# A change to a kernel

A Trainium2 kernel in raw Bass. Each change is traced through the code before it is run; then its result is given, and at the end why.

## The inputs

From the reference program:

~~~python
D_MODEL = 1024
BATCH = 1
SEQ = 256
DEPTH = 1
DEC_BATCH = 8
DEC_SEQ = 8
PAST_LEN = 1024
PAGE_SIZE = 128
GLA_HEADS = 4
GLA_DK = D_MODEL // 2 // GLA_HEADS
GLA_DV = D_MODEL // GLA_HEADS
GLA_LOWRANK = 16
GLA_GATE_NORM = 16.0
GLA_CHUNK = 16
MOBA_HEADS = 8
MOBA_HD = 64
MOBA_BLOCK = 256
MOBA_TOPK = 3
MOBA_QCHUNK = 16
ROPE_THETA = 10000.0
N_EXPERTS = 32
TOP_K = 4
D_FF = D_MODEL
SWIGLU_LIMIT = 7.0
SWIGLU_ALPHA = 1.702
MOE_BLOCK = 128
EPS = 1e-6
GLA_KW = GLA_HEADS * GLA_DK
GLA_VW = GLA_HEADS * GLA_DV
MOBA_W = MOBA_HEADS * MOBA_HD
IN_SPLITS = (GLA_KW, GLA_KW, GLA_VW, GLA_VW, GLA_LOWRANK, MOBA_W, MOBA_W, MOBA_W, D_MODEL, D_MODEL)
IN_WIDTH = 2 * GLA_KW + 2 * GLA_VW + GLA_LOWRANK + 3 * MOBA_W + 2 * D_MODEL
kernel_name = 'hybrid_gla_moba_moe_decode_step'
_drawn_inputs = setup_inputs
def setup_inputs(seed: int = 0) -> dict:
    key = jax.random.key(seed)
    ks = jax.random.split(key, 32)
    n_pages = PAST_LEN // PAGE_SIZE
    n_used = DEC_BATCH * n_pages
    n_pool = n_used + (n_used + 3) // 4
    def nrm(k, shape, scale):
        return jax.random.normal(k, shape, jnp.float32) * scale
    D = D_MODEL
    return {
        'x_prompt': nrm(ks[0], (BATCH, SEQ, D), 1.0),
        'x_sample': nrm(ks[1], (DEC_BATCH, DEC_SEQ, D), 1.0),
        'cache_k': nrm(ks[2], (DEPTH, n_pool, PAGE_SIZE, MOBA_HEADS, MOBA_HD), 1.0),
        'cache_v': nrm(ks[3], (DEPTH, n_pool, PAGE_SIZE, MOBA_HEADS, MOBA_HD), 1.0),
        'state_gla': nrm(ks[4], (DEPTH, DEC_BATCH, GLA_HEADS, GLA_DK, GLA_DV), 1.0),
        'page_table': jax.random.permutation(ks[5], n_pool)[:n_used].reshape(DEC_BATCH, n_pages).astype(jnp.int32),
        'c_prompt': nrm(ks[6], (BATCH, D), 1.0),
        'c_sample': nrm(ks[7], (DEC_BATCH, D), 1.0),
        'w_ada': nrm(ks[8], (DEPTH, D, 6 * D), D ** -0.5),
        'b_ada': nrm(ks[9], (DEPTH, 6 * D), 0.01),
        'g_norm1': 1.0 + nrm(ks[10], (DEPTH, D), 0.02),
        'w_in': nrm(ks[11], (DEPTH, D, IN_WIDTH), D ** -0.5),
        'w_gla_a2': nrm(ks[12], (DEPTH, GLA_LOWRANK, GLA_KW), GLA_LOWRANK ** -0.5),
        'b_gla_a2': nrm(ks[13], (DEPTH, GLA_KW), 0.1),
        'g_gla_head': 1.0 + nrm(ks[14], (DEPTH, GLA_DV), 0.02),
        'w_proj_gla': nrm(ks[15], (DEPTH, GLA_VW, D), GLA_VW ** -0.5),
        'w_proj_moba': nrm(ks[16], (DEPTH, MOBA_W, D), MOBA_W ** -0.5),
        'w_out': nrm(ks[17], (DEPTH, D, D), D ** -0.5),
        'g_norm2': 1.0 + nrm(ks[18], (DEPTH, D), 0.02),
        'w_router': nrm(ks[19], (DEPTH, D, N_EXPERTS), D ** -0.5),
        'b_router': nrm(ks[20], (DEPTH, N_EXPERTS), 0.01),
        'w_gate_up': nrm(ks[21], (DEPTH, N_EXPERTS, D, 2 * D_FF), D ** -0.5),
        'b_gate_up': nrm(ks[22], (DEPTH, N_EXPERTS, 2 * D_FF), 0.01),
        'w_down': nrm(ks[23], (DEPTH, N_EXPERTS, D_FF, D), D_FF ** -0.5),
        'b_down': nrm(ks[24], (DEPTH, N_EXPERTS, D), 0.01),
        'g_final': 1.0 + nrm(ks[25], (D,), 0.02),
    }
def setup_inputs(seed=0):
    import zlib
    import numpy as np
    out = dict(_drawn_inputs(seed))
    spreads = {}
    factors = {'g_norm1': 2.721,
     'g_gla_head': 3.607,
     'b_gate_up': 38.225,
     'b_down': 55.177,
     'g_final': 7.639,
     'g_norm2': 3.526,
     'b_router': 6.247}
    for name, (base, spread) in spreads.items():
        noise = np.random.default_rng([zlib.crc32(name.encode()), seed]).standard_normal(out[name].shape)
        drawn = base * np.exp(spread * noise) if base else spread * noise
        out[name] = __import__('jax').numpy.asarray(drawn.astype(out[name].dtype))
    for name, factor in factors.items():
        out[name] = (out[name] * factor).astype(out[name].dtype)
    return out
~~~

## The kernel

This version passes the check below. Parts that the changes do not touch are left out, as marked.

~~~python
from contextlib import ExitStack
import concourse.bass as bass
from concourse import mybir
F32 = mybir.dt.float32
I32 = mybir.dt.int32
U32 = mybir.dt.uint32
ACT = mybir.ActivationFunctionType
ALU = mybir.AluOpType
AX = mybir.AxisListType.X
P = 128
D = 1024
KD = D // P
NP_TOK, NB, LS = 256, 8, 8
NS_TOK = NB * LS
T = NP_TOK + NS_TOK
TILES = ((0, 128), (128, 128), (256, 64))
GH, DK, DV = 4, 128, 256
# ... lines 18 to 23 stand in the diff
PAGE, NPAGES = 128, 8
BLOCK = 256
NBLK = PAGE * NPAGES // BLOCK
NEG = -1e30
GATE_NORM = 16.0
LEVELS = (16, 32, 64)
CLAMP = 38.0 * GATE_NORM
EPS = 1e-6
NE, TOPK = 32, 4
BT = 64
NX = 19
NCOL = 52
FREE = 1024
LIMIT, ALPHA = 7.0, 1.702
C_GQ, C_GK, C_GV, C_GR, C_GA = 0, 512, 1024, 2048, 3072
C_MQ, C_MK, C_MV, C_BA, C_BB = 3088, 3600, 4112, 4624, 5648
# ... lines 40 to 53 left out
def constants():
# ... lines 55 to 70 left out
    half = HD // 2
# ... lines 72 to 92 left out
        self.engine, self.sem, self.fixed, self.local, self.loop, self.per = engine, sem, 0, 0, None, 0
# ... lines 94 to 103 left out
def decoder_layer(nc, x_prompt, x_sample, cache_k, cache_v, state_gla, page_table, c_prompt, c_sample,
# ... lines 105 to 107 left out
    with ExitStack() as ctx:
# ... lines 109 to 138 left out
        oTm = part(mem, o + 9472, PAIRS, T)
# ... lines 140 to 143 left out
        mqT = part(mem, o + 13312, PAIRS, T)
        mkT = part(mem, o + 14592, PAIRS, T)
        mv_tok = part(mem, o + 15872, 3, MH * HD)
# ... lines 147 to 153 left out
        raw = part(mem, g0 + 3072, MH * HD)
# ... lines 155 to 157 left out
        rot = part(mem, g0, 2, 3, MH * HD)
# ... lines 159 to 161 left out
        om_tok = part(mem, g0 + 2304, 2, MH * HD)
        kTs = part(mem, g0, PAIRS, PAGE * NPAGES)
# ... lines 164 to 166 left out
        qs = part(mem, g0 + 6336, PAIRS, 32)
# ... lines 168 to 267 left out
        ps = ctx.enter_context(nc.psum_tensor("ps", [P, 8, 512], F32))
# ... lines 269 to 278 left out
        fm_ps, fm_sb, gr_sb, tm_ps, tm_sb = (sem(n) for n in ("fm_ps", "fm_sb", "gr_sb", "tm_ps", "tm_sb"))
        gla_d, gla_a, q128_sb = sem("gla_d"), sem("gla_a"), sem("q128_sb")
        kt_ps, kt_sb, km_sb, qm_sb, att_ps, att_sb, d_ps, s_new, o_part = (
            sem(n) for n in ("kt_ps", "kt_sb", "km_sb", "qm_sb", "att_ps", "att_sb", "d_ps", "s_new", "o_part"))
        o_sq, o_inv, o_norm, ot_ps, ot_sb, s_first = (sem(n) for n in ("o_sq", "o_inv", "o_norm", "ot_ps", "ot_sb", "s_first"))
        ms_ps, ms_max, ms_exp, mt_ps, mt_sb, mo_ps, mo_sb, mot_ps, mot_sb = (
            sem(n) for n in ("ms_ps", "ms_max", "ms_exp", "mt_ps", "mt_sb", "mo_ps", "mo_sb", "mot_ps", "mot_sb"))
# ... lines 286 to 312 left out
        for c, c0 in enumerate((C_GV, C_GV + 512, C_MQ, C_MK, C_MV)):
            w2d[N_TM[c]] = (w_in2, c0)
        for c in range(2):
            w2d[N_GR[c]], w2d[N_BA + c], w2d[N_BA + 2 + c] = (w_in2, C_GR + 512 * c), (w_in2, C_BA + 512 * c), (w_in2, C_BB + 512 * c)
        for n, w, c0 in ((N_PROJ, w_proj_gla, 512), (N_PROJ + 2, w_out, 0), (N_PROJ + 3, w_out, 512)):
            w2d[n] = (w[0], c0)
# ... lines 319 to 351 left out
        def _(sp):
# ... lines 353 to 357 left out
            def load(n):
                if n >= PRE:
                    sp.wait_ge(*used[n - PRE])
                if n in w2d:
                    w, c0 = w2d[n]
                    sp.dma_start(item(n), w[:, c0:c0 + 512].rearrange("(k p) n -> p k n", p=P)).then_inc(land[n % PRE], 16)
# ... lines 364 to 472 left out
        def _(pe):
# ... lines 474 to 492 left out
            def ada(g, q):
                if q == 0 and g:
                    pe.wait_ge(mod_done, g)
                elif q == 0:
                    pe.wait_ge(cT_sb, 1)
                wait_item(pe, N_ADA[g][q])
                w = ring[:, N_ADA[g][q] % PRE, :].rearrange("p (k n) -> p k n", k=2)
                for k in range(2):
                    for j in range(4):
                        last = mm(ps[32 * j:32 * j + 32, 3 if g == 2 else 6, :], scT[:, 2 * q + k, :], w[:, k, 512 * j:512 * j + 512],
                                  start=q == 0 and k == 0, stop=q == 3 and k == 1)
                last.then_inc(ada_ps, 1)
# ... lines 505 to 509 left out
            for q in range(4):
                ada(0, q)
            ada_rows(0)
            def fm_free(n):
                if n >= 3:
                    pe.wait_ge(fm_sb, n - 2)
# ... lines 516 to 534 left out
            pe.wait_ge(fm_sb, 1)
# ... lines 536 to 538 left out
            for c in range(5):
# ... lines 540 to 545 left out
                            last = mm(ps[0:n, 3 + t, :], hT[:, k, t0:t0 + n], item(N_TM[c])[:, k, :], start=k == 0, stop=k == KD - 1)
                            continue
                        for f in range(2):
                            last = mm(ps[64 * f:64 * f + 64, 5, 0:256], hT[:, k, t0:t0 + n], item(N_TM[c])[:, k, 256 * f:256 * f + 256],
                                      start=k == 0, stop=k == KD - 1)
                    last.then_inc(tm_ps, 1)
                    if c == 4 and t == 0:
                        ada_rows(1)
                if c < 4:
                    ada(1, c)
            fm_item(13, N_GR[0])
            fm_item(17, N_GR[1])
            pe.wait_ge(tm_sb, 12)
            for j in range(8):
                which, p = divmod(j, 4)
                fm_free(21 + j)
# ... lines 562 to 568 stand in the diff
                t, h = divmod(u, GH)
                cols = slice(t * P, (t + 1) * P)
                if u == 1:
                    pe.wait_ge(kt_sb, 1)
                elif u > 1:
                    pe.wait_ge(att_sb, u if u >= GH else u - 1)
                for j, (kk, qq) in enumerate(((ekT, eqT), (elT, e0T), (k32, q32), (k64, q64))):
                    last = mm(ps[:, SCORE_BANKS[u], j * P:(j + 1) * P], kk[:, h, cols], qq[:, h, cols], start=True, stop=True)
                last.then_inc(att_ps, 1)
            def o_and_delta(u):
                t, h = divmod(u, GH)
                values = v_tok[:, t, h * DV:(h + 1) * DV]
                pe.wait_ge(att_sb, u + 1)
                if u >= 2:
                    pe.wait_ge(o_norm, u - 1)
                if t:
# ... lines 585 to 588 left out
                pe.wait_ge(kt_sb, 3)
                if u >= 2:
                    pe.wait_ge(s_first, min(u - 1, GH))
                if u > GH + 1:
                    pe.wait_ge(s_new, u - 1 - GH)
                mm(ps[:, u % 2, 0:DV], k_tok[:, t, h * DK:(h + 1) * DK], values, start=True, stop=True).then_inc(d_ps, 1)
            def o_transposes(t):
                n = TILES[t][1]
                pe.wait_ge(o_norm, GH * (t + 1))
                if t:
                    pe.wait_ge(ot_sb, t)
                for m in range(KD):
                    to = ps[:, 7 if m < 4 else 2, (m % 4) * n:(m % 4 + 1) * n]
                    if t < 2:
                        last = tr(to, o_tok[:, m * P:(m + 1) * P])
                    else:
# ... lines 605 to 610 stand in the diff
                        last = tr(ps[:, (2, 7)[t], h * DK:(h + 1) * DK], k128[:, h, t0:t0 + n])
# ... lines 612 to 623 stand in the diff
            def sample_scores(h):
                n, s0 = NS_TOK, slice(NP_TOK, T)
                pe.wait_ge(att_sb, 2 * GH + h)
                mm(ps[0:n, 4, 0:n], ekT[:, h, s0], eqT[:, h, s0], start=True, stop=True).then_inc(att_ps, 1)
            def sample_out(h):
                u = 2 * GH + h
                pe.wait_ge(att_sb, u + 1)
                pe.wait_ge(qm_sb, h + 1)
                pe.wait_ge(o_norm, u - 1)
                for j in range(4):
                    mm(ps[32 * j:32 * j + 32, 5 + u % 2, 0:DV], att_s[:, u % 2, 32 * j:32 * j + 32], v_tok[:, 2, h * DV:(h + 1) * DV],
                       start=True, stop=False)
                for a in range(2):
                    for j in range(4):
                        c = 2 * j + a
                        prior = ring[:, (N_S0 + c // 4) % PRE, ((c % 4) * GH + h) * DV:((c % 4) * GH + h + 1) * DV]
                        last = mm(ps[32 * j:32 * j + 32, 5 + u % 2, 0:DV], qm[:, h % 2, c, :], prior, start=False, stop=a == 1)
                last.then_inc(o_part, 1)
            def sample_deltas(h, a):
                pe.wait_ge(km_sb, h + 1)
                for i in range(4 * a, 4 * a + 4):
                    rows = slice(32 * (i % 4), 32 * (i % 4) + 32)
                    pe.wait_ge(s_new, max(GH, GH + 8 * h + i - 3))
                    if h == 0 and i == 2:
                        pe.wait_ge(ot_sb, 2)
                    mm(ps[:, DELTA_BANKS[i % 4], 0:DV], km[rows, h % 2, a, :], v_tok[rows, 2, h * DV:(h + 1) * DV],
                       start=True, stop=True).then_inc(d_ps, 1)
            def gate_steps(n, bank, k0, k1):
                it, m = N_BA + (n - 29) // 4, (n - 29) % 4
                if k0 == 0:
                    wait_item(pe, it)
                    pe.wait_ge(fm_sb, n if bank == 3 else n - 1)
                    if n == 42:
                        pe.wait_ge(ms_max, MH)
                for k in range(k0, k1):
                    last = mm(ps[:, bank, 0:T], item(it)[:, k, m * P:(m + 1) * P], hT[:, k, :], start=k == 0, stop=k == KD - 1)
                if k1 == KD:
                    last.then_inc(fm_ps, 1)
            sample_scores(0)
            wait_item(pe, N_S0)
            wait_item(pe, N_S0 + 1)
            sample_out(0)
            ada_rows(2)
            o_transposes(1)
            pe.wait_ge(mod_done, 3)
# ... lines 669 to 689 stand in the diff
                    pe.wait_ge(mt_sb, h - 1)
                for j in range(3):
                    last = tr(ps[:, 4 + h % 2, j * P:(j + 1) * P], pexp[:, h % 2, j * P:(j + 1) * P])
                last.then_inc(mt_ps, 1)
            def prompt_values(h):
                pe.wait_ge(mt_sb, h + 1)
                if h >= 2:
                    pe.wait_ge(mo_sb, h - 1)
                bank, hs = 6 + h % 2, slice(h * HD, (h + 1) * HD)
                mm(ps[:, bank, 0:HD], ptp[:, h % 2, 0:P], mv_tok[:, 0, hs], start=True, stop=True)
# ... lines 700 to 723 stand in the diff
                for t in range(2):
                    last = tr(ps[:, 4 + p // 2, (p % 2) * 256 + t * P:(p % 2) * 256 + (t + 1) * P], om_tok[:, t, p * P:(p + 1) * P])
            last.then_inc(mot_ps, 1)
            gate_steps(42, gate_bank(42), 4, KD)
            def probs_copied(n):
                pe.wait_ge(cp_a, n)
                pe.wait_ge(cp_d, n)
            TURN_STEPS = ((0, 0, 8), (1, 0, 8), (2, 0, 4), (2, 4, 8), (3, 0, 4), (3, 4, 8))
            def cache_keys(b, half, par, j0=0, j1=2 * PAIRS):
                nk = N_CACHE + 2 * par
                pe.wait_ge(land[nk % PRE], half * (16 * NPAGES) + landed[nk])
                for jj in range(j0, j1):
                    p, f = divmod(jj, 2)
                    if jj >= 3:
                        pe.wait_ge(kt2_sb, b * 8 + jj - 2)
                    for q in range(4):
                        last = tr(ps[:, jj % 3, q * P:(q + 1) * P], item(nk)[:, 4 * f + q, p * P:(p + 1) * P])
                    last.then_inc(kt2_ps, 1)
            def cache_scores(b):
                pe.wait_ge(kt2_sb, b * 8 + 8)
                pe.wait_ge(q_sb, b + 1)
                for f in range(2):
                    for p in range(PAIRS):
                        mm(ps[32 * p:32 * p + 32, 4 + f, :], qs[:, p, :], kTs[:, p, 512 * f:512 * f + 512], start=True, stop=True)
                for p in range(PAIRS):
                    last = mm(ps[32 * p:32 * p + 32, 6, 0:NS_TOK], qs[:, p, :], mkT[:, p, NP_TOK:T], start=True, stop=True)
# ... lines 750 to 757 left out
            def cache_values(b, half, par):
                nv = N_CACHE + 2 * par + 1
                pe.wait_ge(v_land[par], (half + 1) * (16 * NPAGES))
                for j in range(NPAGES + 1):
                    for p in range(PAIRS):
                        if j < NPAGES:
                            last = mm(ps[32 * p:32 * p + 32, 7, 0:P], pts[:, j, 32 * p:32 * p + 32], item(nv)[:, j, p * P:(p + 1) * P],
                                      start=j == 0, stop=False)
                        else:
                            last = mm(ps[32 * p:32 * p + 32, 7, 0:P], pto[:, 32 * p:32 * p + 32],
                                      mv_tok[:, 2, p * P:(p + 1) * P], start=False, stop=True)
                last.then_inc(co_ps, 1)
            def cache_out(b):
                pe.wait_ge(co_sb, b + 1)
                tr(ps[:, 7, 0:P], osm).then_inc(cot_ps, 1)
            def turn_steps(n, k0, k1):
                if k0 == 0:
# ... lines 775 to 780 stand in the diff
                    last.then_inc(pj_ps, 1)
            def project(n):
                which, m = divmod(n, KD)
                it = N_PROJ + (0 if which == 0 else 1 if which == 1 else 2 + m // 4)
                wait_item(pe, it)
                pe.wait_ge(pj_sb, n - 3)
                kc = PAIRS if which == 1 else KD
                w = ring[:, it % PRE, :].rearrange("p (k n) -> p k n", k=kc)
                src = (oTg, oTm, hT)[which]
                bank = ps[:, n % 4, 0:T]
                c0 = m * P if which == 1 else (m % 4) * P
                for k in range(kc):
                    if n == 16:
                        pe.wait_ge(pj_sb, 9 + k)
                    last = mm(bank, w[:, k, c0:c0 + P], src[:, k, :], start=k == 0, stop=k == kc - 1)
                last.then_inc(pj_ps, 1)
            pe.sem_inc(cot_sb, 1)
            pe.wait_ge(fm_sb, 42)
            cache_keys(0, 0, 0, 0, 4)
            gate_steps(43, gate_bank(43), 0, 4)
            cache_keys(0, 0, 0, 4, 8)
            gate_steps(43, gate_bank(43), 4, KD)
            pe.wait_ge(mot_sb, 2)
            cache_scores(0)
# ... lines 805 to 811 stand in the diff
                cache_keys(b + 1, half + par, 1 - par)
                pe.wait_ge(cot_sb, b)
                cache_values(b - 1, half + par - 1, 1 - par)
                turn_steps(*TURN_STEPS[b - 1])
                cache_probs(b, b * 8 + 16)
                cache_out(b - 1)
            for b in range(1, NB - 1):
                cache_turn(b, b // 2, b % 2)
            cache_scores(NB - 1)
            probs_copied(NB - 1)
            for n in range(4, 7):
                project(n)
            pe.wait_ge(cot_sb, NB - 1)
            cache_values(NB - 2, NB // 2 - 1, 0)
            pe.wait_ge(pj_sb, 7)
            cache_probs(NB - 1, NB * 8)
# ... lines 828 to 850 left out
            def x_rows(t, f, bank):
                t0, n = TILES[t]
                for q in range(4):
                    last = tr(ps[0:n, bank, q * P:(q + 1) * P], xT[:, 4 * f + q, t0:t0 + n])
# ... lines 855 to 886 left out
            for tt in range(3):
                nn, cols = TILES[tt][1], slice(NE * (tt + 1), 4 * NE)
# ... lines 889 to 904 left out
                    last.then_inc(h2t_ps, 1)
            pe.wait_ge(gate_x_sb, 1)
            for f in range(2):
                for q in range(4):
                    last = mm(ps[0:NS_TOK, 6 + f, q * P:(q + 1) * P], gate_x[:, 4 * f + q, :], ident, start=True, stop=True)
                last.then_inc(row_ps, 1)
            def gather(par, n):
                pe.wait_ge(hot_sb, n + 1)
                for t, (_, rows) in enumerate(TILES):
                    for f in range(2):
                        last = mm(ps[64 * f:64 * f + 64, 0, :], hot[par][0:rows, t, :], h2_tok[0:rows, t, 512 * f:512 * f + 512],
                                  start=t == 0, stop=t == 2)
                last.then_inc(xg_ps, 1)
            def tokens_t(n):
                pe.wait_ge(xg_sb, n + 1)
                for j in range(4):
# ... lines 921 to 928 stand in the diff
            def gate_up(n, weights):
                pe.wait_ge(xe_sb, n + 1)
                for s in range(PRE):
                    pe.wait_ge(land[s], weights + land0[s])
                    w = ring[:, s, :].rearrange("p (k n) -> p k n", k=2)
                    for k in range(2):
                        for q in range(4):
                            out = ps[64 * (q % 2):64 * (q % 2) + 64, 2 + q // 2, :]
                            last = mm(out, xeT[:, 2 * (s % 2) + k, s // 2, :], w[:, k, 512 * q:512 * q + 512], start=False, stop=s == 3 and k == 1)
                    last.then_inc(slot_used, 1)
            def act_t(n):
                pe.wait_ge(act_sb, n + 1)
                for c in range(4):
                    last = tr(ps[:, 1, c * P:(c + 1) * P], act_m[:, c:c + 4 * P - 3:4])
                last.then_inc(at_ps, 1)
            def down(n, weights, copied):
# ... lines 945 to 954 left out
            def combine(par, t, bank, done, y=None):
                t0, n = TILES[t]
                y = y_out[par] if y is None else y
                for f in range(2):
                    rows = slice(64 * f, 64 * f + 64)
                    last = mm(ps[0:n, bank + f, :], spread[par][rows, t0:t0 + n], y[rows, :], start=True, stop=True)
                last.then_inc(done, 1)
            def expert(par, n):
                pe.wait_ge(y_sb, n)
                gather(1 - par, n + 1)
                pe.wait_ge(spread_sb, n)
                pe.wait_ge(gated_sb, n * 3 - 1)
                combine(1 - par, 0, 4 + 2 * ((1 - par) % 2), comb_ps)
                act_t(n)
                pe.wait_ge(gated_sb, n * 3)
                combine(1 - par, 1, 4 + 2 * ((2 - par) % 2), comb_ps)
                down(n, (n + 1) * 16, n + 2)
                tokens_t(n + 1)
                pe.wait_ge(gated_sb, n * 3 + 1)
                pe.sem_inc(turns, 1)
                combine(1 - par, 2, 4 + 2 * ((3 - par) % 2), comb_ps)
                gate_up_bias(1 - par)
                gate_up(n + 1, (n + 2) * 16)
# ... lines 978 to 985 stand in the diff
            pe.wait_ge(pair_sb, 1)
            for j in range(3 * TOPK):
                nn = TILES[j // TOPK][1]
                last = mm(ps[0:BT, 7, 0:2 * NCOL], row_oh[0:nn, j, :], pair_oh[0:nn, :, j, :], start=j == 0, stop=j == 3 * TOPK - 1)
            last.then_inc(slots_ps, 1)
            for t, (t0, n) in enumerate(TILES):
                last = tr(ps[:, 6, t0:t0 + n], g_all[0:n, t, :], n)
            last.then_inc(gall_ps, 1)
            pe.wait_ge(slots_sb, 1)
            combine(1, 0, 6, comb_ps)
            act_t(0)
            combine(1, 1, 4, comb_ps)
            down(0, 16, 2)
            tokens_t(1)
            pe.wait_ge(gated_sb, 1)
            combine(1, 2, 6, comb_ps)
            gate_up_bias(1)
# ... lines 1003 to 1021 left out
            with pe.If(n_extra > 0):
                with pe.Fori(0, NX) as i:
                    with pe.If(i < n_extra):
# ... lines 1025 to 1028 left out
                        gate_up_bias(0)
# ... lines 1030 to 1051 left out
        def _(act):
# ... lines 1053 to 1068 left out
            for n in range(13):
                act.wait_ge(fm_ps, n + 1)
                bank = ps[:, n % 3, 0:T]
                if n == 0:
                    a.copy(gaT[0:16, :], bank[0:16, :]).then_inc(fm_sb, 1)
                elif n < 5:
                    a.copy(gqT[:, n - 1, :], bank).then_inc(fm_sb, 1)
                elif n < 9:
                    a.copy(gkT[:, n - 5, :], bank).then_inc(fm_sb, 1)
                else:
                    h = n - 9
                    a.activation(elT[:, h, :], bank, ACT.Identity, bias=vT[:, V_BA2 + h:V_BA2 + h + 1]).then_inc(fm_sb, 1)
            act.wait_ge(gla_d, 1)
            a.activation(eqT, eqT, ACT.Exp).then_inc(act_step, 1)
            act.wait_ge(act_step, 1)
            a.activation(eqT, eqT, ACT.Ln, bias=1.0).then_inc(gla_a, 1)
            act.wait_ge(gla_d, 3)
            a.activation(ekT, eqT, ACT.Exp, scale=-1.0 / GATE_NORM).then_inc(act_step, 1)
            act.wait_ge(act_step, 2)
            a.activation(eqT, eqT, ACT.Exp, scale=1.0 / GATE_NORM).then_inc(act_step, 1)
            a.activation(e0T, bT, ACT.Exp, scale=1.0 / GATE_NORM).then_inc(gla_a, 1)
            act.wait_ge(gla_d, 4)
            a.activation(elT, elT, ACT.Exp, scale=1.0 / GATE_NORM).then_inc(gla_a, 1)
            for n in range(13, 21):
                act.wait_ge(fm_ps, n + 1)
                a.activation(grT[:, n - 13, :], ps[:, n % 3, 0:T], ACT.Sigmoid).then_inc(fm_sb, 1)
            for n in range(21, 29):
                act.wait_ge(fm_ps, n + 1)
                which, p = divmod(n - 21, 4)
# ... lines 1098 to 1104 stand in the diff
            def gate(n):
                act.wait_ge(fm_ps, n + 1)
                m = n - 29
                a.activation((ba_m + bb_m)[m], ps[:, 3 if m < 4 or n >= 42 else n % 2, 0:T], ACT.Sigmoid).then_inc(fm_sb, 1)
            def head_squares(u):
                act.wait_ge(o_part, u + 1)
                a.activation(tmp[:, 0:DV], ps[:, 5 + u % 2, 0:DV], ACT.Square, accum_out=colA[:, u % 2:u % 2 + 1]).then_inc(act_step, 1)
                act.wait_ge(act_step, 4 + u)
                a.activation(colC[:, u % 2:u % 2 + 1], colA[:, u % 2:u % 2 + 1], ACT.Sqrt, scale=1.0 / DV, bias=eps).then_inc(o_sq, 1)
            def head_normed(u):
                t, h = divmod(u, GH)
                act.wait_ge(o_inv, u + 1)
                if t and h == 0:
                    act.wait_ge(ot_ps, t)
                a.activation(o_tok[:, h * DV:(h + 1) * DV], ps[:, 5 + u % 2, 0:DV], ACT.Identity, scale=colB[:, u % 2:u % 2 + 1]).then_inc(o_norm, 1)
            for t in range(3):
                for h in range(GH):
                    u = GH * t + h
                    if 0 < u < 2 * GH:
                        head_normed(u - 1)
                    head_squares(u)
# ... lines 1126 to 1132 stand in the diff
                        head_normed(u)
                    if t == 2:
                        gate(29 + h)
            def probs_t(h):
                act.wait_ge(mt_ps, h + 1)
# ... lines 1138 to 1144 stand in the diff
                    act.wait_ge(mo_sb, h - 1)
                e = pexp[:, h % 2, :]
                x = pin[:, h % 2, :]
                for t, (c0, c1) in enumerate(((0, P), (P, 3 * P))):
# ... lines 1149 to 1158 stand in the diff
                a.copy(oTm[:, 2 * f:2 * f + 2, 0:NP_TOK], ps[:, 4 + f, :].rearrange("p (a b) -> p a b", b=NP_TOK)).then_inc(mot_sb, 1)
            def cache_keys(b):
                for jj in range(8):
                    act.wait_ge(kt2_ps, b * 8 + jj + 1)
                    f = jj % 2
                    a.copy(kTs[:, jj // 2, 512 * f:512 * f + 512], ps[:, jj % 3, :]).then_inc(kt2_sb, 1)
            def cache_exp(b):
                act.wait_ge(cs_max, b + 1)
                for j in range(NBLK + 1):
                    c0, c1 = (BLOCK * j, BLOCK * (j + 1)) if j < NBLK else (PAGE * NPAGES, PAGE * NPAGES + NS_TOK)
                    src = ps[:, 4 + j // 2, (j % 2) * BLOCK:(j % 2 + 1) * BLOCK] if j < NBLK else tmp[:, 0:NS_TOK]
                    last = a.activation(pex[:, c0:c1], src, ACT.Exp, scale=HD ** -0.5, bias=colB[:, j:j + 1], accum_out=colC[:, j:j + 1])
                last.then_inc(cs_exp, 1)
                act.wait_ge(cp_ps, b + 1)
                a.copy(pts[:, 0:4, :], ps[:, 0, :].rearrange("p (a b) -> p a b", b=P))
                a.copy(pto[0:NS_TOK, :], ps[0:NS_TOK, 2, 0:P]).then_inc(cp_a, 1)
            gate(42)
            cache_keys(0)
            gate(43)
            cache_keys(1)
            cache_exp(0)
            gate(44)
# ... lines 1181 to 1191 left out
            def x_rows(i, t, f, bank):
                n = TILES[t][1]
                row_copied(i, x_res[0:n, t, 512 * f:512 * f + 512], ps[0:n, bank, :])
# ... lines 1195 to 1238 left out
            for f in range(2):
                rows = slice(64 * f, 64 * f + 64)
                last = a.copy(gate_y[rows, :], gate_p[rows, 512 * f:512 * f + 512])
# ... lines 1242 to 1269 left out
        def _(dve):
# ... lines 1271 to 1340 left out
            def decay(step):
                if step == 0:
                    dve.wait_ge(fm_sb, 13)
# ... lines 1344 to 1382 left out
            for n in range(15):
                c, t = divmod(n, 3)
                rows = TILES[t][1]
                dve.wait_ge(tm_ps, n + 1)
                bank = ps[0:rows, 3 + t, :]
                if t == 2:
                    to = v_tok[0:rows, 2, 512 * c:512 * c + 512] if c < 2 else raw[0:rows, :] if c < 4 else mv_tok[0:rows, 2, :]
# ... lines 1390 to 1393 left out
                    if c in (2, 3):
                        link(last)
                        bank = raw[0:rows, :]
                    else:
                        last.then_inc(tm_sb, 1)
                elif c < 2:
                    v.tensor_copy(v_tok[0:rows, t, 512 * c:512 * c + 512], bank).then_inc(tm_sb, 1)
                elif c == 4:
                    v.tensor_copy(mv_tok[0:rows, t, :], bank).then_inc(tm_sb, 1)
                if 2 <= c < 4:
                    x = bank.rearrange("p (h a d) -> p h a d", a=2, d=HD // 2)
                    r = rot[0:rows, c - 2, t, :].rearrange("p (h a d) -> p h a d", a=2, d=HD // 2)
                    cos = const("cos")[0:rows, None, 32 * t:32 * t + 32].to_broadcast([rows, MH, 32])
                    sin = const("sin")[0:rows, None, 32 * t:32 * t + 32].to_broadcast([rows, MH, 32])
                    s = tmp[0:rows, 0:256].rearrange("p (h d) -> p h d", d=32)
# ... lines 1409 to 1419 left out
            for m in range(8):
                dve.wait_ge(fm_sb, 14 + m)
                v.tensor_tensor(grT[:, m, :], ps[:, (13 + m) % 3, 0:T], grT[:, m, :], ALU.mult).then_inc(gr_sb, 1)
            dve.wait_ge(fm_sb, 29)
# ... lines 1424 to 1435 left out
                dve.wait_ge(s_first, h + 1)
                dve.wait_ge(o_part, u + 1)
                v.scalar_tensor_tensor(state[:, h, :], state[:, h, :], e128[:, h, t:t + 1], ps[:, u % 2, 0:DV], ALU.mult, ALU.add).then_inc(s_new, 1)
            def inverse(u):
                dve.wait_ge(o_sq, u + 1)
                if u >= 2:
                    dve.wait_ge(o_norm, u - 1)
                v.reciprocal(colB[:, u % 2:u % 2 + 1], colC[:, u % 2:u % 2 + 1]).then_inc(o_inv, 1)
            def gated(t):
                t0, n = TILES[t]
                dve.wait_ge(ot_ps, t + 1)
                for f in range(2):
                    for j in range(2):
                        src = ps[:, 2 if f else 7, 0:4 * n].rearrange("p (h j n) -> p j h n", j=2, n=n)[:, j]
                        gr = grT[:, 4 * f:4 * f + 4, t0:t0 + n].rearrange("p (h j) n -> p j h n", j=2)[:, j]
                        to = oTg[:, 4 * f:4 * f + 4, t0:t0 + n].rearrange("p (h j) n -> p j h n", j=2)[:, j]
# ... lines 1452 to 1458 stand in the diff
                if h >= 2:
                    dve.wait_ge(o_part, 2 * GH + h - 1)
                    dve.wait_ge(d_ps, 2 * GH + 8 * (h - 1))
                else:
                    dve.wait_ge(att_ps, 2 * GH)
                    dve.wait_ge(kt_sb, 1)
                q = e0T[:, h, NP_TOK:T].rearrange("p (j a l) -> p j a l", a=2, l=LS)
                for a in range(2):
                    to = qm[:, h % 2].rearrange("p (j a) n -> p j a n", a=2)[:, :, a, LS * a:LS * a + LS]
                    last = v.tensor_copy(to, q[:, :, a, :])
                last.then_inc(qm_sb, 1)
                v.tensor_tensor(km[:, h % 2], ks_tok[h][:, None, :].to_broadcast([P, 2, DK]),
                                const("rows_s")[:, :, None].to_broadcast([P, 2, DK]), ALU.mult).then_inc(km_sb, 1)
            def sample_masked(h):
                n, u = NS_TOK, 2 * GH + h
                if h >= 2:
# ... lines 1475 to 1498 left out
                for i, c in enumerate(DELTAS):
                    if i == 4:
                        if h + 1 < GH:
                            sample_masks(h + 1)
                        inverse(u)
                    dve.wait_ge(d_ps, 2 * GH + 8 * h + i + 1)
                    dve.wait_ge(o_part, u + 1)
                    s0 = ring[:, (N_S0 + c // 4) % PRE, ((c % 4) * GH + h) * DV:((c % 4) * GH + h + 1) * DV]
                    v.scalar_tensor_tensor(s0, s0, edec[:, h, 16 + c:17 + c], ps[:, DELTA_BANKS[i % 4], 0:DV], ALU.mult, ALU.add).then_inc(s_new, 1)
            gated(2)
            dve.wait_ge(gs_out, 16)
            def prompt_out(h):
                dve.wait_ge(mo_ps, h + 1)
                link(v.reciprocal(colD[:, 2 * (h % 2):2 * (h % 2) + 2], colC[:, 2 * (h % 2):2 * (h % 2) + 2]))
                for t in range(2):
                    last = v.tensor_scalar(om_tok[:, t, h * HD:(h + 1) * HD], ps[:, 6 + h % 2, t * HD:(t + 1) * HD],
# ... lines 1515 to 1523 stand in the diff
                if h == 0:
                    dve.wait_ge(cst2_in, 16)
                link(v.tensor_tensor(x, ps[:, 2 + h % 2, 0:384], const("causal"), ALU.add))
                v.tensor_reduce(colA[:, 0:1], x[:, 0:P], AX, ALU.max)
                link(v.tensor_reduce(colA[:, 1:2], x[:, P:3 * P], AX, ALU.max))
                v.tensor_scalar(colB[:, 2 * (h % 2):2 * (h % 2) + 2], colA[:, 0:2], -HD ** -0.5, None, ALU.mult).then_inc(ms_max, 1)
            prompt_out(MH - 2)
            prompt_out(MH - 1)
            dve.wait_ge(mot_sb, 2)
            v.memset(pto[NS_TOK:P, :], 0.0)
            link(v.memset(qs, 0.0))
            def queries(b):
                for hh in range(2):
                    rows = slice(64 * hh, 64 * hh + 64)
                    last = v.tensor_copy(qs[rows, :, 8 * hh:8 * hh + 8], mqT[rows, :, bass.ds(b * LS + NP_TOK, LS)])
                last.then_inc(q_sb, 1)
            def cache_max(b):
# ... lines 1541 to 1560 left out
                link(v.tensor_scalar(colB[:, 4:5], colD[:, 5:6], -HD ** -0.5, None, ALU.mult))
# ... lines 1562 to 1571 left out
            def cache_out(b):
                dve.wait_ge(cot_ps, b + 1)
                for hh in range(2):
                    rows = slice(64 * hh, 64 * hh + 64)
                    src = ps[rows, 7, 0:P].rearrange("p (a r) -> p a r", r=32)[:, :, 8 * hh:8 * hh + 8]
                    last = v.tensor_copy(oTm[rows, :, bass.ds(b * LS + NP_TOK, LS)], src)
                last.then_inc(cot_sb, 1)
            def projected(n):
                which, m = divmod(n, KD)
                dve.wait_ge(pj_ps, n + 1)
                bank = ps[:, 3, 0:T] if n < 4 else ps[:, n % 4, 0:T]
                if which == 0:
                    v.tensor_tensor(ba_m[m], bank, ba_m[m], ALU.mult).then_inc(pj_sb, 1)
                elif which == 1:
                    link(v.tensor_tensor(bbT[:, m, :], bank, bbT[:, m, :], ALU.mult))
                    v.tensor_tensor(hT[:, m, :], ba_m[m], bbT[:, m, :], ALU.add).then_inc(pj_sb, 1)
                else:
                    v.scalar_tensor_tensor(xT[:, m, 0:NP_TOK], bank[:, 0:NP_TOK], modT[:, 2, m, 0:1], xT[:, m, 0:NP_TOK], ALU.mult, ALU.add)
                    w = tmp[:, 0:NS_TOK].rearrange("p (b l) -> p b l", l=LS)
                    link(v.tensor_tensor(w, bank[:, NP_TOK:T].rearrange("p (b l) -> p b l", l=LS),
# ... lines 1592 to 1668 left out
            def token_slots(par, n):
                for t, (_, rows) in enumerate(TILES):
                    v.tensor_scalar(hot[par][0:rows, t, :], const("iota")[0:rows, :], 1.0, slot1[0:rows, t, bass.ds(n, 1)], ALU.add, ALU.is_equal)
# ... lines 1672 to 1710 left out
            for t0, t1, n in ((0, 2, P), (2, 3, NS_TOK)):
                js = slice(TOPK * t0, TOPK * t1)
# ... lines 1713 to 1745 left out
            def summed(t, bank):
                n = TILES[t][1]
                g = (gate_s if t == 2 else gate_p)[0:n, :]
                return (v.tensor_tensor(y_gated[0:n, :].rearrange("p (f d) -> p f d", f=2), ps[0:n, bank:bank + 2, :],
                                        g.rearrange("p (f d) -> p f d", f=2), ALU.mult),
                        lambda: v.tensor_tensor(x_res[0:n, t, :], x_res[0:n, t, :], y_gated[0:n, :], ALU.add))
            def add_rows(t, bank, tiles):
                dve.wait_ge(comb_ps, tiles + 1)
                dve.wait_ge(sum_sb, tiles)
                first, second = summed(t, bank)
# ... lines 1756 to 1761 left out
            for half in range(2):
                rows = slice(BT * half, BT * half + BT)
                v.tensor_scalar(tok_f[rows, :], ps[0:BT, 7, 0:NCOL], float(FREE), None, ALU.add)
                v.tensor_copy(gate_sl[rows, :], ps[0:BT, 7, NCOL:2 * NCOL])
# ... lines 1766 to 1878 left out
~~~

## The check

Each version is built for the chip and then run in the instruction-level simulator with its race detector on. The run must end, and the outputs must be finite and agree with the reference within bounds. A version can fail by a data race, a semaphore race, a deadlock, NaN or inf, wrong values, a read of memory that it has not written, or a refusal by the build. The simulator fills memory that was never written with NaN and refuses most reads of bytes that still belong to an earlier tile.

## Change 1, to the kernel above

~~~diff
--- before.py
+++ after.py
@@ -18,6 +18,7 @@
 CH = 16
 DELTAS = [4 * (j % 2) + 2 * (j // 2) + i for i in range(2) for j in range(4)]
 DELTA_BANKS = (0, 1, 2, 7)
+ADA_UNITS = (2, 4, 5, 6)
 SCORE_BANKS = (4, 2, 4, 2, 4, 4, 4, 4)
 MH, HD = 8, 64
 PAIRS = MH // 2
@@ -562,7 +563,6 @@
                 for t, (t0, n) in enumerate(TILES):
                     last = tr(ps[:, (21 + j) % 3, t0:t0 + n], rot[0:n, which, t, p * P:(p + 1) * P], n)
                 last.then_inc(fm_ps, 1)
-            pe.wait_ge(fm_sb, 29)
             pe.wait_ge(gla_d, 5)
             pe.wait_ge(tm_sb, 15)
             def att_scores(u):
@@ -605,6 +605,7 @@
                         last = mm(to, o_tok[:, m * P:(m + 1) * P], ident.rearrange("p (q i) -> p q i", i=32)[:, :, 0:16], start=True, stop=True)
                 last.then_inc(ot_ps, 1)
             att_scores(0)
+            pe.wait_ge(fm_sb, 29)
             for t, (t0, n) in enumerate(TILES):
                 for h in range(GH):
                     if t < 2:
@@ -612,12 +613,12 @@
                     else:
                         for f in range(2):
                             last = mm(ps[64 * f:64 * f + 64, 3, h * DK:(h + 1) * DK], elT[:, h, t0:t0 + n], ident, start=True, stop=True)
-            last.then_inc(kt_ps, 1)
+                last.then_inc(kt_ps, 1)
             for u in range(2 * GH):
                 if u + 1 < 2 * GH:
                     att_scores(u + 1)
-                if u >= GH:
-                    ada(2, u - GH)
+                if u in ADA_UNITS:
+                    ada(2, ADA_UNITS.index(u))
                 o_and_delta(u)
                 if u == GH:
                     o_transposes(0)
@@ -669,21 +670,27 @@
             for h in range(GH):
                 if h + 1 < GH:
                     sample_scores(h + 1)
-                sample_deltas(h, 0)
+                if h:
+                    sample_deltas(h, 0)
                 gate_steps(29 + h, 3, 0, 4)
-                sample_deltas(h, 1)
+                sample_deltas(h, 1 if h else 0)
                 gate_steps(29 + h, 3, 4, 8)
+                if h == 0:
+                    sample_deltas(h, 1)
                 if h + 1 < GH:
                     sample_out(h + 1)
             def gate_bank(n):
                 return n % 2 if n < 42 else 3
-            def prompt_scores(h):
-                p, q0 = h // 2, HD * (h % 2)
-                if h >= 2:
-                    pe.wait_ge(ms_max, h - 1)
-                bank = 2 + h % 2
-                mm(ps[:, bank, 0:128], mqT[q0:q0 + HD, p, 0:128], mkT[q0:q0 + HD, p, 0:128], start=True, stop=True)
-                mm(ps[:, bank, 128:384], mqT[q0:q0 + HD, p, 128:256], mkT[q0:q0 + HD, p, 0:256], start=True, stop=True).then_inc(ms_ps, 1)
+            def prompt_scores(p):
+                if p:
+                    pe.wait_ge(ms_max, 2 * p)
+                else:
+                    pe.wait_ge(fm_sb, 33)
+                for c0, c1, n in ((0, 128, 128), (128, 256, 256)):
+                    for hh in range(2):
+                        rows = slice(HD * hh, HD * hh + HD)
+                        last = mm(ps[:, 2 + hh, c0:c0 + n], mqT[rows, p, c0:c1], mkT[rows, p, 0:n], start=True, stop=True)
+                last.then_inc(ms_ps, 1)
             def prompt_probs(h):
                 pe.wait_ge(ms_exp, h + 1)
                 if h >= 2:
@@ -700,24 +707,27 @@
                 mm(ps[:, bank, HD:2 * HD], ptp[:, h % 2, P:2 * P], mv_tok[:, 0, hs], start=True, stop=False)
                 mm(ps[:, bank, HD:2 * HD], ptp[:, h % 2, 2 * P:3 * P], mv_tok[:, 1, hs], start=False, stop=True).then_inc(mo_ps, 1)
             pe.wait_ge(s_new, 9 * GH)
-            for h in range(MH):
-                n = 33 + h
-                gate_steps(n, gate_bank(n), 0, 3)
-                if h == 0:
+            for p in range(PAIRS):
+                n = 33 + 2 * p
+                gate_steps(n, gate_bank(n), 0, 4)
+                if p == 0:
                     o_transposes(2)
-                    gate_steps(n, gate_bank(n), 3, 6)
+                    gate_steps(n, gate_bank(n), 4, 6)
                     pe.wait_ge(ot_sb, 3)
-                if h >= 2:
-                    prompt_values(h - 2)
-                prompt_scores(h)
-                gate_steps(n, gate_bank(n), 3 if h else 6, KD)
-                if h:
-                    prompt_probs(h - 1)
+                else:
+                    prompt_values(2 * p - 2)
+                    gate_steps(n, gate_bank(n), 4, 6)
+                    prompt_values(2 * p - 1)
+                prompt_scores(p)
+                gate_steps(n, gate_bank(n), 6, KD)
+                gate_steps(n + 1, gate_bank(n + 1), 0, 6)
+                prompt_probs(2 * p)
+                gate_steps(n + 1, gate_bank(n + 1), 6, KD)
+                prompt_probs(2 * p + 1)
+            gate_steps(41, gate_bank(41), 0, 4)
             prompt_values(MH - 2)
-            gate_steps(41, gate_bank(41), 0, 4)
-            prompt_probs(MH - 1)
+            prompt_values(MH - 1)
             gate_steps(41, gate_bank(41), 4, KD)
-            prompt_values(MH - 1)
             gate_steps(42, gate_bank(42), 0, 4)
             pe.wait_ge(mo_sb, MH)
             for p in range(PAIRS):
@@ -775,6 +785,8 @@
                     pe.wait_ge(aux_in, 16)
                     if n:
                         pe.wait_ge(pj_sb, n)
+                    else:
+                        pe.wait_ge(fm_sb, 45)
                 for k in range(k0, k1):
                     last = mm(ps[:, 3, 0:T], aux[:, k, n * P:n * P + P], oTg[:, k, :], start=k == 0, stop=k == KD - 1)
                 if k1 == KD:
@@ -805,7 +817,6 @@
             cache_keys(1, 0, 1)
             gate_steps(44, gate_bank(44), 0, KD)
             cache_probs(0, 16)
-            pe.wait_ge(fm_sb, 45)
             def cache_turn(b, half, par):
                 cache_scores(b)
                 probs_copied(b)
@@ -921,8 +932,8 @@
                     c0 = 2 * P * (j // 2) + j % 2
                     last = tr(ps[:, 1, j * P:(j + 1) * P], x_in[:, c0:c0 + 2 * P - 1:2])
                 last.then_inc(xe_ps, 1)
-            def gate_up_bias(par):
-                for q in range(4):
+            def gate_up_bias(par, quarters=range(4)):
+                for q in quarters:
                     rows = slice(32 * (q // 2), 32 * (q // 2) + 32)
                     mm(ps[64 * (q % 2):64 * (q % 2) + 64, 2 + q // 2, :], sel_e[rows, par:par + 1].to_broadcast([32, BT]),
                        b_gu[rows, 512 * (q % 2):512 * (q % 2) + 512], start=True, stop=False)
@@ -978,8 +989,9 @@
             pe.wait_ge(bias_in, 64)
             pe.wait_ge(h2t_sb, 6)
             gather(0, 0)
-            gate_up_bias(0)
+            gate_up_bias(0, (0, 1))
             tokens_t(0)
+            gate_up_bias(0, (2, 3))
             gate_up(0, 16)
             gather(1, 1)
             pe.wait_ge(row_sb, 10)
@@ -1098,7 +1110,9 @@
                 a.copy((mqT, mkT)[which][:, p, :], ps[:, n % 3, 0:T]).then_inc(fm_sb, 1)
             act.wait_ge(kt_ps, 1)
             a.copy(k_tok[:, 0, :], ps[:, 2, :]).then_inc(kt_sb, 1)
+            act.wait_ge(kt_ps, 2)
             a.copy(k_tok[:, 1, :], ps[:, 7, :]).then_inc(kt_sb, 1)
+            act.wait_ge(kt_ps, 3)
             for h in range(0, GH, 2):
                 last = a.copy(late[:, 7168 - 640 * h:7168 - 640 * h + 2 * DK], ps[:, 3, h * DK:(h + 2) * DK])
             last.then_inc(kt_sb, 1)
@@ -1126,7 +1140,7 @@
                     if t == 0:
                         act.wait_ge(d_ps, u + 1)
                         a.copy(state[:, h, :], ps[:, u % 2, 0:DV]).then_inc(s_first, 1)
-                    if u == 2 * GH - 1:
+                    if u == ADA_UNITS[-1] + 1:
                         act.wait_ge(ada_ps, 12)
                         a.copy(mod_sb, ps[:, 3, :]).then_inc(mod_rows, 1)
                     if u >= 2 * GH - 1:
@@ -1138,7 +1152,7 @@
                 if h >= 2:
                     act.wait_ge(mo_ps, h - 1)
                 a.copy(ptp[:, h % 2, :], ps[:, 4 + h % 2, 0:384]).then_inc(mt_sb, 1)
-            for h in range(MH):
+            def prompt_exp(h):
                 act.wait_ge(ms_max, h + 1)
                 if h >= 2:
                     act.wait_ge(mt_ps, h - 1)
@@ -1149,10 +1163,13 @@
                     last = a.activation(e[:, c0:c1], x[:, c0:c1], ACT.Exp, scale=HD ** -0.5, bias=colB[:, 2 * (h % 2) + t:2 * (h % 2) + t + 1],
                                         accum_out=colC[:, 2 * (h % 2) + t:2 * (h % 2) + t + 1])
                 last.then_inc(ms_exp, 1)
-                gate(33 + h)
-                if h:
-                    probs_t(h - 1)
-            probs_t(MH - 1)
+            for p in range(PAIRS):
+                gate(33 + 2 * p)
+                prompt_exp(2 * p)
+                prompt_exp(2 * p + 1)
+                probs_t(2 * p)
+                gate(34 + 2 * p)
+                probs_t(2 * p + 1)
             gate(41)
             act.wait_ge(mot_ps, 1)
             for f in range(2):
@@ -1452,7 +1469,7 @@
                         last = v.scalar_tensor_tensor(to, src, vT[:, V_GH + j:V_GH + j + 1], gr, ALU.mult, ALU.mult)
                 last.then_inc(ot_sb, 1)
             masked(0)
-            dve.wait_ge(kt_ps, 1)
+            dve.wait_ge(kt_ps, 3)
             v.memset(qm, 0.0)
             link(v.memset(att_s, 0.0))
             def sample_masks(h):
@@ -1515,9 +1532,10 @@
                                            colD[:, 2 * (h % 2) + t:2 * (h % 2) + t + 1], None, ALU.mult)
                 last.then_inc(mo_sb, 1)
             for h in range(MH):
-                if h >= 2:
+                if h >= 2 and h % 2 == 0:
                     prompt_out(h - 2)
-                dve.wait_ge(ms_ps, h + 1)
+                    prompt_out(h - 1)
+                dve.wait_ge(ms_ps, h // 2 + 1)
                 if h >= 2:
                     dve.wait_ge(ms_exp, h - 1)
                 x = pin[:, h % 2, :]
~~~

### Trace

1. The hunks in order.
- `ADA_UNITS = (2, 4, 5, 6)` is a new constant.
- `pe.wait_ge(fm_sb, 29)` moves from before `att_scores(0)` to after it.
- `kt_ps` is incremented once per tile, so it reaches 3 instead of 1 (banks 2, 7, 3).
- `ada(2, q)` (bank 3) runs at units 2, 4, 5, 6 instead of 4 to 7.
- For h=0 the `sample_deltas` calls move later among the gate steps.
- `prompt_scores` takes a pair (banks 2 and 3, `ms_ps` reaching 4), and the PE prompt loop is rebuilt.
- The `fm_sb` 45 wait moves into `turn_steps`.
- `gate_up_bias` can be split (banks 2, 3).
- ACT gets waits for `kt_ps` 2 and 3, the `mod_sb` copy condition, and `prompt_exp` with a pair loop.
- DVE gets `kt_ps` 3, paired `prompt_out`, and `ms_ps` at `h // 2 + 1`.

2. Is `att_scores(0)` safe without `fm_sb` 29? It writes bank 4. That bank was last read by DVE for the tm items, and `pe.wait_ge(tm_sb, 15)` covers that read. Its operands come from the decay chain, guarded by the retained `gla_d` 5. `fm_sb` 29 protects the ACT copies from banks 0 to 2, and the wait still stands before the first transpose into bank 2. DVE waits `fm_sb` 29 itself before the attention loop, so an earlier `att_ps` 1 does not let it run into the copies. Closed on the printed lines; the final decay step is left out.

3. Three `kt_ps` increments. The line sits inside `for t`, outside `for h`, so the values are 1, 2, 3 after banks 2, 7, 3. ACT waits 1 and reads bank 2 while PE writes 7, then 2 and reads 7 while PE writes 3, then 3 and reads 3. The banks are disjoint, and the Trainium skill's PSUM page makes bank × quadrant the collision unit. `att_scores(1)` writes bank 2 after `kt_sb` 1, which is the copy of bank 2. `o_and_delta(0)` waits `kt_sb` 3, so `k_tok` and bank 3 are done. DVE's `memset(qm)` now waits 3, so it still follows every transpose. Could `k_tok` share bytes with `k128` or `elT`, which PE still reads while ACT writes `k_tok` tile 0? The allocation lines are left out, as are any other users of `kt_ps`; no printed line shows an overlap.

4. `ada(2, ·)` earlier. At u=2, `o_and_delta(0)` has already waited `kt_sb` 3, so bank 3's reader is finished. SCORE_BANKS use 4 and 2, outputs 5 and 6, deltas 0 and 1, and `o_transposes(0)` 7 and 2, so nothing else writes bank 3 in units 2 to 6. `ada(2,0)` waits `mod_done` 2, whose source `ada_rows(1)` was issued in the tm loop. The DVE half is left out. Ring items keep their order. Each is consumed after earlier ones, and `ada_ps` is still 9 to 12 in order. ACT copies at `u == 7`, as `2 * GH - 1` did, waiting `ada_ps` 12. PE issues that increment at unit 6, before `o_and_delta(7)`. No cycle appears.

5. Sample part, h=0. The PE order is gate 29 steps 0–3, deltas 0–3, gate steps 4–7, deltas 4–7, `sample_out(1)`. The `d_ps` order stays 9 to 16. `gate_steps(29)` needs its ring item and `fm_sb` 29, and ACT's `gate(29)` gets `fm_ps` 30. DVE's delta loop waits `o_part` 9, already issued. For h≥1 the order is unchanged: deltas, gate, deltas, gate. Closed.

6. Prompt scores and banks. At p=0, `ot_sb` 3 frees bank 2 (o_transposes(2)) and the new `fm_sb` 33 frees bank 3 (gate 32 copy). At p=2, `ms_max` 4 means DVE finished heads 2 and 3, both banks. The two hh matmuls use row tiles 0 and 64, but hh=0 always writes bank 2 and hh=1 bank 3. The row-tile hazard in one bank is thus avoided. Each output region is a single start/stop group, so clearing the bank's bits loses nothing. Gates 33 to 41 alternate banks 1 and 0, waiting `fm_sb` n-1: gate 35 waits 34, which is gate 33's copy. Good.

7. Deadlock walk.
- p=0: PE finishes gate 33, does gate 34 steps 0–5 (`fm_sb` 33), and `prompt_probs(0)` waits `ms_exp` 1. ACT has gate 33, then exp 0 with `ms_max` 1. DVE needs `ms_ps` 1, already issued. PE completes gate 34, and probs(1) waits `ms_exp` 2. ACT exp 1 precedes `probs_t(0)`. Good.
- p=1: `prompt_values(0)` waits `mt_sb` 1. `prompt_values(1)` waits `mt_sb` 2, from `probs_t(1)` after ACT gate 34, whose `fm_ps` 35 is issued. DVE at h=2 runs `prompt_out(0)` and `(1)` on `mo_ps` 1, 2, both before `prompt_scores(1)`. It then waits `ms_ps` 2. ACT exp 3 waits `mo_sb` 2, satisfied.
- p=3: values(4) waits `mt_sb` 5 and `mo_sb` 3, values(5) waits `mt_sb` 6 and `mo_sb` 4. DVE gave `mo_sb` 4 at h=4. probs(7) waits `mt_sb` 6.
- Tail: values(6) waits `mt_sb` 7 and `mo_sb` 5, values(7) waits 8 and 6. DVE at h=6 gives 6. Gate 42 waits `fm_sb` 42 and `ms_max` 8. ACT's gate 41 has its `fm_ps` 42. No cycle.

8. Reuse of double buffers. `pexp[h%2]`: exp(h) waits `mt_ps` h-1, the transposes of h-2. `ptp[h%2]`: `mo_ps` h-1, values h-2. `pin` and `colB`: DVE waits `ms_exp` h-1. `colC`: exp waits `mo_sb` h-1, the `prompt_out(h-2)` read. Could `colA` be a same-engine hazard now that odd heads skip `prompt_out`? The next write follows a linked add, and since DVE is strict FIFO the wait on that add covers the earlier read too; the later write cannot precede the read. Heads 0 and 1 already ran in that shape. Banks 4/5 and 6/7 are guarded by `mt_sb` and `mo_sb` h-1. Closed.

9. `fm_sb` 45 later. Bank 3 is written next by `turn_steps(0, 0, 8)`, which has k0=0 and n=0 and so executes the new wait. Between are `cache_scores(1)` (banks 4–6), `cache_keys(2)` (banks 0–2) and `cache_values(0)` (bank 7). `cache_scores(1)` follows `cache_probs(0)`. Its waits are left out, but later turns use the same ordering with no `fm_sb` wait. `probs_copied(1)` covers banks 0–2 before the keys. Bank 7 was drained by `mo_sb` 8. ACT issues gate 44 after `cache_exp(0)`, whose needs precede this wait, so no deadlock.

10. Bias split. Quarters 0 and 1 start both halves of bank 2, `tokens_t(0)` writes bank 1, and quarters 2 and 3 start both halves of bank 3, all before `gate_up(0, 16)` accumulates. The default `range(4)` is reusable. Numbers are unchanged.

11. Weighing. No certain fault is found. Leftover risk sits in the unprinted allocation of `k_tok`, unprinted users of `kt_ps`, and the place of `mod_done` 2. The riskiest new access is head 1's score write to bank 3 before gate 34, closed by `pe.wait_ge(fm_sb, 33)`. The forecast is a pass.

Verdict before the run: it passes the check (chance of passing: 83 in 100).

### Result

The version passed the check. It also gave the right result on a Trainium2 chip.

## Why change 1 passed

A near version failed with a data race:

~~~text
PsumBankConflict: PSUM bank conflict (core 0): PE WRITE(ps) and the earlier Activation READ(ps) both use PSUM bank 3, partitions 0-31, and nothing orders them: the earlier instruction is Activation instruction #102 and engine PE is only synchronized with Activation instructions through #101.
Prior Instruction I-4200 : ACT Activation wait:S[fm_ps]>=33 out=[dt.float32@ring_set+23808:[[24576, 128], [1, 320]]] in=[dt.float32@ps_set+1536:[[4096, 128], [1, 320]], 0, 1, 0] func=ActivationFunctionType.Sigmoid  update:S[fm_sb]++1
[cut]
~~~

From that version to this one:

~~~diff
--- before.py
+++ after.py
@@ -685,4 +685,6 @@
                 if p:
                     pe.wait_ge(ms_max, 2 * p)
+                else:
+                    pe.wait_ge(fm_sb, 33)
                 for c0, c1, n in ((0, 128, 128), (128, 256, 256)):
                     for hh in range(2):
~~~

The tightest place is the first pair of prompt scores. `prompt_scores(0)` now writes bank 3 for head 1 through `ps[:, 2 + hh, ...]`, right after part of gate 33. Gate 32 was the last user of bank 3: ACT's `gate(32)` waits `fm_ps` 33, reads the bank and raises `fm_sb` to 33. Before `prompt_scores(0)`, `gate_steps(33, ...)` waits only `fm_sb` 32 (`n - 1`, bank 1), and `ot_sb` 3 concerns banks 7 and 2. `pe.wait_ge(fm_sb, 33)` is what orders the write behind that read.

The near version lacks this line. Its message names a Sigmoid read at `ps_set+1536`, which is bank 3, with `wait:S[fm_ps]>=33`, and a PE write synchronized only one ACT instruction short of it.

The earlier kernel needed no such wait. Head 1's scores followed `gate_steps(34, ...)`, whose own wait is `fm_sb` 33. Later pairs wait `ms_max` 2p. The deciding rule is the Trainium skill's on PSUM: two engines may not touch one bank × quadrant at once. The message enforces it, and the skill page calls a real overlap a hardware error.

The trace in hindsight. The forecast was right. Step 6 decided it: it names `fm_sb` 33 as freeing bank 3 from the gate 32 copy, and step 11 ranks that access as the riskiest. The near version's message confirms it. The recounts hold: `ada_ps` 9 to 12, `d_ps` 9 to 16, `fm_sb` 34 after gate 33's copy, and `mo_sb` 6 from DVE at h=6. Steps 2, 3, 4 and 9 rest partly on left-out lines: the final decay step, the allocation of `k_tok` and other users of `kt_ps`, the DVE half of `mod_done`, and the waits of `cache_probs`. The clean run settles those doubts for the checker. The right result on the chip is one observation and proves no ordering by itself.

To carry over. When work is paired or hoisted so that a PSUM bank is written earlier, find the bank's last reader and the semaphore value its completion gives, then check that a wait of at least that value still precedes the new first write. The old protection may have been the wait of an unrelated block that used to come between.
